# A change to a kernel

A Trainium2 kernel in Tile. Each change is traced through the code before it is run; then its result is given, and at the end why.

## The inputs

From the reference program:

~~~python
D_MODEL = 1024
BATCH = 1
SEQ = 512
DEPTH = 1
GRID_W = 64
D_A = D_MODEL
A_BLOCKS = 16
A_BW = D_A // A_BLOCKS
CONV_W = 4
RG_C = 8.0
N_HEADS = 16
HEAD_DIM = 64
D_B = N_HEADS * HEAD_DIM
WIN_R = 8
WIN_C = 16
IN_SPLITS = (D_A, D_A, D_B, D_B, D_B, D_B, D_MODEL, D_MODEL)
IN_COLS = sum(IN_SPLITS)
EPS = 1e-6
kernel_name = "hybrid_rglru_natten_gated_encoder"
_drawn_inputs = setup_inputs
def setup_inputs(seed: int = 0) -> dict:
    key = jax.random.key(seed)
    ks = jax.random.split(key, 26)
    n = lambda k, shp, s: jax.random.normal(k, shp, jnp.float32) * s
    def lam_init(k):
        a0 = jax.random.uniform(k, (DEPTH, D_A), jnp.float32, 0.9, 0.999)
        u = a0 ** (1.0 / RG_C)
        return jnp.log(u) - jnp.log1p(-u)
    return {
        "x": n(ks[0], (BATCH, SEQ, D_MODEL), 1.0),
        "c": n(ks[1], (BATCH, D_MODEL), 1.0),
        "g_pre": 1.0 + n(ks[2], (DEPTH, D_MODEL), 0.02),
        "w_c": n(ks[3], (DEPTH, D_MODEL, 3 * D_MODEL), D_MODEL ** -0.5),
        "b_c": n(ks[4], (DEPTH, 3 * D_MODEL), 0.02),
        "w_in": n(ks[5], (DEPTH, D_MODEL, IN_COLS), D_MODEL ** -0.5),
        "conv_w": n(ks[6], (DEPTH, CONV_W, D_A), CONV_W ** -0.5),
        "conv_b": n(ks[7], (DEPTH, D_A), 0.02),
        "w_r_f": n(ks[8], (DEPTH, A_BLOCKS, A_BW, A_BW), A_BW ** -0.5),
        "b_r_f": n(ks[9], (DEPTH, D_A), 0.02),
        "w_i_f": n(ks[10], (DEPTH, A_BLOCKS, A_BW, A_BW), A_BW ** -0.5),
        "b_i_f": n(ks[11], (DEPTH, D_A), 0.02),
        "lam_f": lam_init(ks[12]),
        "w_r_b": n(ks[13], (DEPTH, A_BLOCKS, A_BW, A_BW), A_BW ** -0.5),
        "b_r_b": n(ks[14], (DEPTH, D_A), 0.02),
        "w_i_b": n(ks[15], (DEPTH, A_BLOCKS, A_BW, A_BW), A_BW ** -0.5),
        "b_i_b": n(ks[16], (DEPTH, D_A), 0.02),
        "lam_b": lam_init(ks[17]),
        "rpb": n(ks[18], (DEPTH, N_HEADS, 2 * WIN_R - 1, 2 * WIN_C - 1), 0.1),
        "w_pa": n(ks[19], (DEPTH, D_A, D_MODEL), D_A ** -0.5),
        "w_pb": n(ks[20], (DEPTH, D_B, D_MODEL), D_B ** -0.5),
        "w_o": n(ks[21], (DEPTH, D_MODEL, D_MODEL), D_MODEL ** -0.5),
        "g_final": 1.0 + n(ks[22], (D_MODEL,), 0.02),
    }
def setup_inputs(seed=0):
    import zlib
    import numpy as np
    out = dict(_drawn_inputs(seed))
    spreads = {}
    factors = {'g_pre': 3.217,
     'b_r_f': 41.145,
     'b_i_f': 30.907,
     'b_r_b': 44.594,
     'b_i_b': 30.159,
     'rpb': 8.0,
     'g_final': 7.741}
    for name, (base, spread) in spreads.items():
        noise = np.random.default_rng([zlib.crc32(name.encode()), seed]).standard_normal(out[name].shape)
        drawn = base * np.exp(spread * noise) if base else spread * noise
        out[name] = __import__('jax').numpy.asarray(drawn.astype(out[name].dtype))
    for name, factor in factors.items():
        out[name] = (out[name] * factor).astype(out[name].dtype)
    return out
~~~

## The kernel

This version passes the check below.

~~~python
import heapq
import concourse.bass as bass
import concourse.tile as tile
from concourse import mybir
from concourse.masks import make_identity
from concourse._compat import with_exitstack
F32 = mybir.dt.float32
F32R = mybir.dt.float32r
AF = mybir.ActivationFunctionType
ALU = mybir.AluOpType
P = 128
S = 512
D = 1024
KD = D // P
NT = S // P
GW = 64
ROWS = S // GW
NH = 16
RPB_C = 31
RPB_N = 15 * RPB_C
PAD = 16
RPB_L = NH * RPB_N + 2 * PAD
EPS = 1e-6
BIG = 1e30
BLOCKS = [(0, 24, 8), (8, 32, 0), (24, 32, 0), (40, 24, 0)]
class Clock:
    def __init__(self):
        self.now = 0.0
        self.n = 0
        self.heap = []
    def spawn(self, gen, delay=0.0):
        self.n += 1
        heapq.heappush(self.heap, (self.now + delay, self.n, gen))
    def run(self):
        while self.heap and self.heap[0][0] <= self.now:
            _, _, gen = heapq.heappop(self.heap)
            d = next(gen, None)
            if d is not None:
                self.spawn(gen, d)
    def drain(self):
        while self.heap:
            self.now = max(self.now, self.heap[0][0])
            self.run()
@with_exitstack
def layer(ctx, tc, x, par, w_c, bc_gate, w_in, w_blk, rpb, amask, w_pa, w_pb, w_o, g_final, out):
    nc = tc.nc
    cp = ctx.enter_context(tc.tile_pool(name="cp", bufs=1))
    s2 = ctx.enter_context(tc.tile_pool(name="s2", bufs=76))
    wp = ctx.enter_context(tc.tile_pool(name="wp", bufs=3))
    tp = ctx.enter_context(tc.tile_pool(name="tp", bufs=4))
    ps = ctx.enter_context(tc.tile_pool(name="ps", bufs=1, space=bass.MemoryType.PSUM))
    dp = ctx.enter_context(tc.tile_pool(name="dp", bufs=1, space=bass.MemoryType.DRAM))
    ck = Clock()
    cnt = [0]
    def nm(s):
        cnt[0] += 1
        return f"{s}_{cnt[0]}"
    def T2(dt=F32):
        return s2.tile([P, S], dt, tag="s2", name=nm("s2"))
    def bank(tag, bufs):
        return ps.tile([P, 512], F32, tag=tag, name=nm(tag), bufs=bufs)
    def acc():
        return bank("acc", 3)
    def col(name):
        return tp.tile([P, 1], F32, tag=name, name=nm(name), bufs=6)
    def split_lo(eng, lo, src, hi):
        eng.tensor_tensor(lo, src, hi.bitcast(F32), op=ALU.subtract)
    def mm(o, a, b, first, last):
        nc.tensor.matmul(o, a, b, start=first, stop=last)
        n = 1
        for d in b.shape[1:]:
            n *= d
        ck.now += max(n, 256) / 2400.0 + 0.003
    def mm3(o, lh, ll, rh, rl, first, last):
        mm(o, lh, rh, first, False)
        mm(o, lh, rl, False, False)
        mm(o, ll, rh, False, last)
    ident = cp.tile([P, P], F32, name="ident")
    make_identity(nc, ident)
    onesc = cp.tile([P, P], F32, name="onesc")
    nc.gpsimd.memset(onesc, 1.0)
    prm = cp.tile([P, 120], F32, name="prm")
    silc = cp.tile([P, KD], F32, name="silc")
    msk = cp.tile([P, 80], F32, name="msk")
    par_sb = cp.tile([120, P], F32, name="par_sb")
    nc.sync.dma_start(par_sb, par)
    wc4 = w_c[:, 0:2 * D].rearrange("(k p) (s c) -> p k s c", p=P, s=2)
    wc_t, wv_t = {}, {}
    def wc_load(k, q):
        t = wp.tile([P, 4, 2, P], F32, tag="wraw", name=nm("wc"), bufs=5)
        for s in range(2):
            nc.sync.dma_start(t[:, :, s, :], wc4[:, 4 * q:4 * q + 4, s, k * P:(k + 1) * P])
        wc_t[k, q] = t
    def wv_load(k):
        t = wp.tile([P, D], F32, tag=("whi", "wlo")[k % 2], name=nm("wv"), bufs=3)
        nc.sync.dma_start(t, w_in[k * P:(k + 1) * P, 4 * D:5 * D])
        wv_t[k] = t
    xt = []
    for t in range(NT):
        a = wp.tile([P, D], F32, tag=("whi", "wlo")[t % 2], name=nm("xt"), bufs=3)
        nc.sync.dma_start(a, x[t * P:(t + 1) * P, :])
        xt.append(a)
        if t >= 2:
            wc_load(0, t - 2)
    wv_load(0)
    for q in range(2):
        wc_load(1, q)
    wv_load(1)
    pp = bank("pt", 2)
    nc.tensor.transpose(pp[:, :120], par_sb, ident[:120, :120])
    nc.vector.tensor_copy(prm, pp[:, :120])
    nc.scalar.activation(silc, prm[:, 0:8], AF.Sigmoid)
    nc.vector.tensor_tensor(silc, silc, prm[:, 0:8], op=ALU.mult)
    def rstd_of(ssq):
        var = col("var")
        nc.vector.tensor_scalar(var, ssq, 1.0 / D, EPS, op0=ALU.mult, op1=ALU.add)
        sd = col("sd")
        nc.scalar.activation(sd, var, AF.Sqrt)
        r = col("r")
        nc.vector.reciprocal(r, sd)
        q = col("q")
        nc.vector.tensor_tensor(q, r, r, op=ALU.mult)
        nc.vector.scalar_tensor_tensor(q, q, -0.5, var, op0=ALU.mult, op1=ALU.mult)
        r2 = col("r2")
        nc.vector.scalar_tensor_tensor(r2, q, 1.5, r, op0=ALU.add, op1=ALU.mult)
        return r2
    def norm(t):
        ssq = (col("ssq"), col("ssq"))
        junk = (T2(), T2())
        nc.scalar.activation(junk[0], xt[t][:, :512], AF.Square, accum_out=ssq[0])
        nc.vector.tensor_tensor_reduce(out=junk[1], in0=xt[t][:, 512:], in1=xt[t][:, 512:], scale=1.0, scalar=0.0,
                                       op0=ALU.mult, op1=ALU.add, accum_out=ssq[1])
        nc.vector.tensor_tensor(ssq[0], ssq[0], ssq[1], op=ALU.add)
        r = rstd_of(ssq[0])
        nc.vector.tensor_scalar(xt[t], xt[t], r, None, op0=ALU.mult)
    gaccs = {}
    def gemv_ops(k):
        g = [tp.tile([P, 2 * P], F32, tag="gacc", name=nm("gacc"), bufs=6) for _ in range(2)]
        gaccs[k] = g[0]
        for q in range(2):
            for kk in range(4):
                src = wc_t[k, q][:, kk, :, :].rearrange("p s c -> p (s c)")
                sc = silc[:, 4 * q + kk:4 * q + kk + 1]
                t = g[kk % 2]
                if q == 0 and kk < 2:
                    nc.vector.tensor_scalar(t, src, sc, None, op0=ALU.mult)
                else:
                    nc.vector.scalar_tensor_tensor(t, src, sc, t, op0=ALU.mult, op1=ALU.add)
                yield
        nc.vector.tensor_tensor(g[0], g[0], g[1], op=ALU.add)
        yield
    def take(gen, n):
        for _ in range(n):
            next(gen, None)
    gv = [gemv_ops(k) for k in range(KD)]
    for t in range(3):
        norm(t)
    take(gv[0], 4)
    norm(3)
    take(gv[0], 9)
    gp = bank("pt", 2)
    scs, shs = {}, {}
    def gemv_pe(k):
        for s in range(2):
            nc.tensor.matmul(gp[:, 2 * k + s:2 * k + s + 1], gaccs[k][:, s * P:(s + 1) * P], onesc[:, 0:1],
                             start=True, stop=True)
    def modulate(k):
        sc = col("sc")
        nc.vector.tensor_scalar(sc, gp[:, 2 * k + 1:2 * k + 2], prm[:, 24 + k:25 + k], 1.0, op0=ALU.add, op1=ALU.add)
        sh = col("sh")
        nc.vector.tensor_tensor(sh, gp[:, 2 * k:2 * k + 1], prm[:, 16 + k:17 + k], op=ALU.add)
        nc.vector.tensor_tensor(sc, sc, prm[:, 8 + k:9 + k], op=ALU.mult)
        scs[k], shs[k] = sc, sh
    hh, hl = {}, {}
    vh, vl = {}, {}
    xT = {}
    def v_split(k):
        for n in range(2):
            src = wv_t[k][:, n * 512:(n + 1) * 512]
            vh[k, n], vl[k, n] = T2(F32R), T2(F32R)
            nc.scalar.copy(vh[k, n], src)
            split_lo(nc.gpsimd, vl[k, n], src, vh[k, n])
    def h_hi(k):
        nc.scalar.activation(xT[k], xT[k], AF.Identity, bias=shs[k], scale=scs[k])
        hh[k] = T2(F32R)
        nc.scalar.copy(hh[k], xT[k])
    def h_lo(k):
        hl[k] = T2(F32R)
        split_lo(nc.vector, hl[k], xT[k], hh[k])
    def x_transpose(k):
        xp = bank(("s", "acc")[k % 2], (2, 3)[k % 2])
        for t in range(NT):
            nc.tensor.transpose(xp[:, t * P:(t + 1) * P], xt[t][:, k * P:(k + 1) * P], ident)
        xT[k] = T2()
        nc.scalar.copy(xT[k], xp)
    x_transpose(0)
    gemv_pe(0)
    modulate(0)
    h_hi(0)
    h_lo(0)
    v_split(0)
    for k in range(1, KD):
        x_transpose(k)
    VU = [(0, t) for t in range(NT)] + [(1, t) for t in range(NT)]
    NV = 7
    vps = {}
    for u, tag, bufs in zip(VU, ("acc", "acc", "acc", "s", "s", "pv", "pt"), (3, 3, 3, 2, 2, 1, 2)):
        vps[u] = bank(tag, bufs)
    def vmm(u, k):
        n, t = u
        ts = slice(t * P, (t + 1) * P)
        mm3(vps[u], hh[k][:, ts], hl[k][:, ts], vh[k, n], vl[k, n], k == 0, k == KD - 1)
    vscr = dp.tile([2, S, D], F32, name="vscr")
    def vout(u):
        n, t = u
        hi = T2(F32R)
        lo = T2(F32R)
        nc.scalar.copy(hi, vps[u])
        split_lo(nc.vector, lo, vps[u], hi)
        for s, a in ((0, hi), (1, lo)):
            nc.sync.dma_start(vscr[s, t * P:(t + 1) * P, n * 512:(n + 1) * 512], a.bitcast(F32))
    jobs = []
    for i in range(KD):
        jobs += [(w_in, 2 * D + i * P, nc.gpsimd), (w_in, 3 * D + i * P, nc.gpsimd)]
    for i in range(0, KD, 2):
        jobs += [(w_in, c * D + j * P, (nc.vector if c == 5 else nc.gpsimd)) for c in (0, 1, 5) for j in (i, i + 1)]
    for i in range(KD):
        jobs += [(w_in, 7 * D + i * P, nc.gpsimd), (w_pb, i * P, nc.vector),
                 (w_in, 6 * D + i * P, nc.gpsimd), (w_pa, i * P, nc.vector)]
    loaded, split, done = [], [], [0]
    def wahead(nl, ns):
        while len(loaded) < min(len(jobs), nl):
            w, c0, eng = jobs[len(loaded)]
            raw = wp.tile([P, KD, P], F32, tag="wraw", name=nm("wraw"), bufs=5)
            nc.sync.dma_start(raw, w[:, c0:c0 + P].rearrange("(k p) c -> p k c", p=P))
            loaded.append(raw)
        while len(split) < min(len(jobs), ns):
            raw, eng = loaded[len(split)], jobs[len(split)][2]
            hi = wp.tile([P, KD, P], F32R, tag="whi", name=nm("whi"), bufs=3)
            nc.scalar.copy(hi, raw)
            lo = wp.tile([P, KD, P], F32R, tag="wlo", name=nm("wlo"), bufs=3)
            split_lo(eng, lo, raw, hi)
            split.append((hi, lo))
    def proj(w, c0, rh, rl):
        n = done[0]
        assert jobs[n][0] is w and jobs[n][1] == c0
        done[0] += 1
        wahead(n + 4, n + 2)
        hi, lo = split[n]
        o = acc()
        for k in range(KD):
            mm3(o, hi[:, k, :], lo[:, k, :], rh[k], rl[k], k == 0, k == KD - 1)
            ck.run()
        return o
    H = (slice(0, 64), slice(64, 128))
    tok = lambda t: t.rearrange("p (r b c) -> p b r c", b=4, c=16)
    def bias_of(pr):
        raw = T2().rearrange("p (h f) -> p h f", h=2)
        base = RPB_L - 1 - (PAD + 2 * pr * RPB_N + RPB_C * (ROWS - 1) + 7 + 255)
        for h in range(2):
            src = bass.AP(rpb.tensor, rpb.offset + base - h * RPB_N, [[RPB_C, ROWS], [1, 16], [1, 256]])
            nc.sync.dma_start(raw[:, h, :], src)
        return raw
    def bias_ops(raw, res):
        part = list(raw.ap)[0]
        for v0, w, m0 in ((0, 32, 0), (8, 24, 32), (0, 24, 56)):
            nb = T2().rearrange("p (h f) -> p h f", h=2)
            res.append(nb)
            mv = msk[:, m0:m0 + w].unsqueeze(1).to_broadcast([P, ROWS, w])
            for h in range(2):
                view = bass.AP(raw.tensor, raw.offset + h * 256 + 255 - v0, [part, [-RPB_C, ROWS], [-1, w]])
                nc.gpsimd.tensor_tensor(nb[:, h, :ROWS * w].rearrange("p (r c) -> p r c", c=w), mv, view, op=ALU.subtract)
                yield
    nbs = {}
    take(gv[1], 3)
    for k in range(KD):
        if k + 2 < KD:
            for q in range(2):
                wc_load(k + 2, q)
            wv_load(k + 2)
        elif k == KD - 2:
            nc.sync.dma_start(msk, amask)
            raw0 = bias_of(0)
            wahead(2, 0)
        else:
            nbs[0] = []
            take(bias_ops(raw0, nbs[0]), 6)
            wahead(3, 1)
        for m, u in enumerate(VU[:NV]):
            vmm(u, k)
            if m == 0 and k + 1 < KD:
                v_split(k + 1)
            if m == 2 and k + 1 < KD:
                take(gv[k + 1], 9)
                gemv_pe(k + 1)
                modulate(k + 1)
                h_hi(k + 1)
                if k + 2 < KD:
                    take(gv[k + 2], 3)
                h_lo(k + 1)
    vt = {}
    def load_v(n):
        for b, (kc0, w, _) in enumerate(BLOCKS):
            for j in range(2):
                for s in range(2):
                    a = T2(F32R)
                    src = vscr[s].rearrange("(r c) d -> r c d", c=GW)[4 * j:4 * j + 4, kc0:kc0 + w, n * 512:(n + 1) * 512]
                    nc.sync.dma_start(a[:4 * w, :].bitcast(F32), src)
                    vt[n, b, j, s] = a
    for u in VU[:NV]:
        vout(u)
    u = VU[NV]
    vps[u] = bank("pt", 2)
    for k in range(KD):
        vmm(u, k)
        if k == 2:
            wahead(4, 2)
            load_v(0)
    ck.spawn(iter([vout(u)]))
    yatt = []
    hhl, hll = [hh[k] for k in range(KD)], [hl[k] for k in range(KD)]
    hhq, hlq = [tok(t) for t in hhl], [tok(t) for t in hll]
    def q_post(o, qa):
        for h in range(2):
            nc.scalar.activation(qa[h][H[h], :], o[H[h], :], AF.Copy, scale=-0.125)
        for h in range(2):
            nc.vector.scalar_tensor_tensor(qa[h][H[1 - h], :], o[H[h], :], -0.125, qa[h][H[h], :].bitcast(F32),
                                           op0=ALU.mult, op1=ALU.subtract)
        yield
    def k_post(o, ka, kb):
        for h in range(2):
            nc.scalar.copy(ka[h][H[h], :], o[H[h], :])
            nc.sync.dma_start(ka[h][H[1 - h], :].bitcast(F32), ka[h][H[h], :].bitcast(F32))
        for h in range(2):
            split_lo(nc.vector, kb[h][H[h], :], o[H[h], :], ka[h][H[h], :])
            nc.sync.dma_start(kb[h][H[1 - h], :].bitcast(F32), kb[h][H[h], :].bitcast(F32))
        yield
    def block(pr, b, qa, ka, kb, nbt, yt):
        n, off = pr // 4, (pr % 4) * P
        kc0, w, _ = BLOCKS[b]
        nk = ROWS * w
        sp = ps.tile([P, 2, 256], F32, tag="s", name=nm("sp"), bufs=2)
        nb = nbt[(1, 0, 0, 2)[b]]
        pe = T2().rearrange("p (h f) -> p h f", h=2)
        mn = [col("mn") for _ in range(2)]
        sm = [col("sum") for _ in range(2)]
        for h in range(2):
            qv = qa[h][:, b * P:(b + 1) * P]
            for i, kt in enumerate((ka, kb)):
                kv = kt[h].rearrange("p (r c) -> p r c", c=GW)[:, :, kc0:kc0 + w]
                mm(sp[:, h, :nk], qv, kv, i == 0, i == 1)
        for h in range(2):
            nc.vector.tensor_tensor_reduce(out=pe[:, h, :nk], in0=sp[:, h, :nk], in1=nb[:, h, :nk], scale=1.0,
                                           scalar=3e38, op0=ALU.add, op1=ALU.min, accum_out=mn[h])
        yield 0.8
        for h in range(2):
            nc.scalar.activation(pe[:, h, :nk], pe[:, h, :nk], AF.Exp, bias=mn[h], scale=-1.0, accum_out=sm[h])
        yield 1.3
        for h in range(2):
            rc = col("rc")
            nc.vector.reciprocal(rc, sm[h])
            nc.vector.tensor_scalar(pe[:, h, :nk], pe[:, h, :nk], rc, None, op0=ALU.mult)
        yield 1.5
        pt = ps.tile([P, 2, 2, P], F32, tag="pt", name=nm("ptp"), bufs=2)
        for h in range(2):
            for j in range(2):
                nc.tensor.transpose(pt[:4 * w, j, h, :], pe[:, h, j * 4 * w:(j + 1) * 4 * w], ident)
                ck.now += 0.109
        yield 0.4
        ph, pl = (T2(F32R).rearrange("p (j h q) -> p j h q", j=2, h=2) for _ in range(2))
        nc.scalar.copy(ph[:4 * w], pt[:4 * w])
        split_lo(nc.vector, pl[:4 * w], pt[:4 * w], ph[:4 * w])
        yield 2.0
        pv = ps.tile([P, 2, P], F32, tag="pv", name=nm("pvp"), bufs=1)
        for j in range(2):
            a = [vt[n, b, j, s][:4 * w, off:off + P] for s in range(2)]
            mm3(pv, a[0], a[1], ph[:4 * w, j], pl[:4 * w, j], j == 0, j == 1)
        yield 0.9
        for h in range(2):
            dst = yt[H[h], :].rearrange("p (r c) -> p r c", c=GW)[:, :, 16 * b:16 * b + 16]
            nc.vector.tensor_copy(dst, pv[H[h], h, :].rearrange("p (r c) -> p r c", c=16))
    def next_bias(pr):
        raw = bias_of(pr)
        yield 3.0
        nbs[pr] = []
        for _ in bias_ops(raw, nbs[pr]):
            yield 0.6
    lam = prm[:, 104:120]
    lt = [cp.tile([P, 16], F32, name=f"lt{i}") for i in range(5)]
    ab, ee, ss, s_2, pol = lt
    nc.vector.scalar_tensor_tensor(ab, lam, -1.0, lam, op0=ALU.mult, op1=ALU.max)
    nc.scalar.activation(ee, ab, AF.Exp, scale=-1.0)
    nc.vector.tensor_scalar(ss, ee, 2.0, None, op0=ALU.add)
    nc.vector.reciprocal(ss, ss)
    nc.vector.tensor_tensor(ss, ss, ee, op=ALU.mult)
    nc.vector.tensor_tensor(s_2, ss, ss, op=ALU.mult)
    nc.vector.tensor_scalar(pol, s_2, 1.0 / 19, 1.0 / 17, op0=ALU.mult, op1=ALU.add)
    for m in (15, 13, 11, 9, 7, 5, 3, 1):
        nc.vector.tensor_tensor(pol, pol, s_2, op=ALU.mult)
        nc.vector.tensor_scalar(pol, pol, 1.0 / m, None, op0=ALU.add)
    nc.vector.tensor_tensor(pol, pol, ss, op=ALU.mult)
    nc.vector.tensor_scalar(ab, lam, -1.0, 0.0, op0=ALU.mult, op1=ALU.max)
    sp8 = cp.tile([P, 16], F32, name="sp8")
    nc.vector.scalar_tensor_tensor(sp8, pol, 2.0, ab, op0=ALU.mult, op1=ALU.add)
    nc.vector.tensor_scalar(sp8, sp8, 8.0, None, op0=ALU.mult)
    sp8n = cp.tile([P, 16], F32, name="sp8n")
    nc.vector.tensor_scalar(sp8n, sp8, -1.0, None, op0=ALU.mult)
    for pr in range(8):
        qa, ka, kb = ((T2(F32R), T2(F32R)) for _ in range(3))
        if pr:
            ck.spawn(next_bias(pr), 6.0)
        if pr == 4:
            load_v(1)
        ck.spawn(q_post(proj(w_in, 2 * D + pr * P, hhq, hlq), qa), 0.1)
        ck.spawn(k_post(proj(w_in, 3 * D + pr * P, hhl, hll), ka, kb), 0.1)
        if pr == 0:
            nbt = nbs[0]
        else:
            nbt = nbs[pr]
        yt = T2()
        yatt.append(yt)
        for b in range(4):
            ck.spawn(block(pr, b, qa, ka, kb, nbt, yt), 5.0 + 4.0 * b)
    gw = {}
    def load_gates(q):
        raws = []
        for g in range(4):
            raw = T2().rearrange("p (t c) -> p t c", t=4)
            nc.gpsimd.memset(raw, 0.0)
            for e in range(2):
                src = w_blk[g, 8 * q:8 * q + 8].rearrange("(t e) i j -> e i t j", e=2)[e]
                nc.sync.dma_start(raw[e * 64:(e + 1) * 64, :, e * 64:(e + 1) * 64], src)
            raws.append(raw)
            yield 1.0
        for g in range(4):
            hi, lo = T2(F32R), T2(F32R)
            rf = raws[g].rearrange("p t c -> p (t c)")
            nc.scalar.copy(hi, rf)
            split_lo(nc.gpsimd, lo, rf, hi)
            for t in range(4):
                gw[g, 4 * q + t] = (hi[:, t * P:(t + 1) * P], lo[:, t * P:(t + 1) * P])
            yield 1.0
    yah, yal, ybh, ybl = {}, {}, {}, {}
    st = {}
    def xa_post(i, o, wait):
        xc = T2()
        nc.scalar.activation(xc, o, AF.Identity, bias=prm[:, 64 + i:65 + i], scale=prm[:, 48 + i:49 + i])
        for j, dd in ((0, -2), (1, -1), (3, 1)):
            wcol = prm[:, 32 + 8 * j + i:33 + 8 * j + i]
            a, b = (xc[:, -dd:], o[:, :dd]) if dd < 0 else (xc[:, :-dd], o[:, dd:])
            nc.vector.scalar_tensor_tensor(a, b, wcol, a, op0=ALU.mult, op1=ALU.add)
        yield 2.6
        xh, xl = T2(F32R), T2(F32R)
        nc.scalar.copy(xh, xc)
        split_lo(nc.vector, xl, xc, xh)
        yield wait
        ri = []
        for g in range(4):
            gp = bank(("s", "pt")[g % 2], 2)
            wh, wl = gw[g, i]
            mm3(gp, wh, wl, xh, xl, True, True)
            yield 0.1
            a = T2()
            nc.scalar.activation(a, gp, AF.Sigmoid, bias=prm[:, 72 + 8 * g + i:73 + 8 * g + i])
            ri.append(a)
        st[i, "ri"] = ri
        yield 2.0
        for g in (1, 3):
            nc.gpsimd.tensor_tensor(ri[g], ri[g], xc, op=ALU.mult)
    def silu(z, res, key):
        t = T2()
        nc.scalar.activation(t, z, AF.Sigmoid)
        nc.vector.tensor_tensor(t, z, t, op=ALU.mult)
        res[key] = t
        yield
    def zb_post(i, z):
        t = T2()
        nc.scalar.activation(t, z, AF.Sigmoid)
        nc.vector.tensor_tensor(t, z, t, op=ALU.mult)
        nc.vector.tensor_tensor(t, t, yatt[i], op=ALU.mult)
        yield 1.6
        ybh[i], ybl[i] = T2(F32R), T2(F32R)
        nc.scalar.copy(ybh[i], t)
        split_lo(nc.vector, ybl[i], t, ybh[i])
    def recur(tiles):
        dec = {}
        for i in tiles:
            for d in range(2):
                r, ig = st[i, "ri"][2 * d:2 * d + 2]
                c = 8 * d + i
                a, a2 = T2(), T2()
                nc.scalar.activation(a, r, AF.Exp, scale=sp8n[:, c:c + 1])
                nc.scalar.activation(r, r, AF.Tanh, scale=sp8[:, c:c + 1])
                yield 1.1
                nc.vector.tensor_tensor(a2, a, a, op=ALU.mult)
                nc.vector.scalar_tensor_tensor(r, a2, 1.0, r, op0=ALU.add, op1=ALU.mult)
                dec[i, d] = (a, a2, r, ig)
        yield 1.0
        for i in tiles:
            hs = []
            for d in range(2):
                a, u, gq, ig = dec[i, d]
                nc.scalar.activation(gq, gq, AF.Sqrt)
                yield 0.6
                nc.vector.tensor_tensor(u, gq, ig, op=ALU.mult)
                f = (lambda t: t) if d == 0 else (lambda t: t[:, ::-1])
                nc.vector.tensor_tensor_scan(f(ig), f(a), f(u), initial=0.0, op0=ALU.mult, op1=ALU.add)
                hs.append(ig)
            nc.gpsimd.tensor_tensor(hs[0], hs[0], hs[1], op=ALU.add)
            st[i, "h"] = hs[0]
        for i in tiles:
            yield 1.8
            y = st[i, "z"]
            nc.vector.tensor_tensor(y, y, st[i, "h"], op=ALU.mult)
            yah[i], yal[i] = T2(F32R), T2(F32R)
            nc.scalar.copy(yah[i], y)
            split_lo(nc.vector, yal[i], y, yah[i])
        for i in tiles:
            del st[i, "ri"], st[i, "h"], st[i, "z"]
    for g in range(4):
        tiles = (2 * g, 2 * g + 1)
        if g % 2 == 0:
            ck.spawn(load_gates(g // 2), 0.0)
        for m, i in enumerate(tiles):
            ck.spawn(xa_post(i, proj(w_in, i * P, hhl, hll), 5.5 - 2.0 * m), 0.1)
        for i in tiles:
            ck.spawn(silu(proj(w_in, D + i * P, hhl, hll), st, (i, "z")), 0.1)
        for i in tiles:
            ck.spawn(zb_post(i, proj(w_in, 5 * D + i * P, hhl, hll)), 0.1)
        ck.spawn(recur(tiles), 0.2)
    gate, gfin = [], []
    def gate_row():
        g = (T2(), T2())
        for kk in range(KD):
            for n in range(2):
                wr = T2()
                nc.sync.dma_start(wr, w_c[kk * P:(kk + 1) * P, 2 * D + n * 512:2 * D + (n + 1) * 512])
                yield 2.0
                if kk == 0:
                    nc.vector.tensor_scalar(g[n], wr, silc[:, 0:1], None, op0=ALU.mult)
                else:
                    nc.vector.scalar_tensor_tensor(g[n], wr, silc[:, kk:kk + 1], g[n], op0=ALU.mult, op1=ALU.add)
        for n in range(2):
            o = bank("pt", 2)
            yield 1.0
            nc.tensor.matmul(o, onesc, g[n], start=True, stop=True)
            ck.now += 0.86
            bcg = T2()
            nc.sync.dma_start(bcg, bc_gate[n * 512:(n + 1) * 512].partition_broadcast(P))
            nc.vector.tensor_tensor(bcg, o, bcg, op=ALU.add)
            gate.append(bcg)
            gf = T2()
            nc.sync.dma_start(gf, g_final[n * 512:(n + 1) * 512].partition_broadcast(P))
            gfin.append(gf)
    mh, ml = {}, {}
    woh, wol = {}, {}
    def sig_post(o, t):
        nc.scalar.activation(t, o, AF.Sigmoid)
        yield
    def mul_post(o, t):
        nc.vector.tensor_tensor(t, t, o, op=ALU.mult)
        yield
    def merge_post(i, o, t, t0):
        nc.vector.tensor_tensor(t, t, o, op=ALU.mult)
        nc.vector.tensor_tensor(t, t, t0, op=ALU.add)
        yield 1.3
        mh[i], ml[i] = T2(F32R), T2(F32R)
        nc.scalar.copy(mh[i], t)
        split_lo(nc.vector, ml[i], t, mh[i])
    def load_wo():
        for n in range(2):
            for k in range(KD):
                raw = wp.tile([P, 512], F32, tag="wraw", name=nm("wo"), bufs=5)
                nc.sync.dma_start(raw, w_o[k * P:(k + 1) * P, n * 512:(n + 1) * 512])
                yield 2.2
                woh[k, n], wol[k, n] = T2(F32R), T2(F32R)
                nc.scalar.copy(woh[k, n], raw)
                split_lo(nc.vector, wol[k, n], raw, woh[k, n])
    order = [range(KD)]
    for i in range(KD):
        if i == 0:
            ck.spawn(gate_row(), 8.0)
        if i == KD - 1:
            ck.spawn(load_wo(), 10.0)
        ts = []
        for w, gc, rh, rl in ((w_pb, 7 * D, ybh, ybl), (w_pa, 6 * D, yah, yal)):
            t = T2()
            ts.append(t)
            ck.spawn(sig_post(proj(w_in, gc + i * P, hhl, hll), t), 0.1)
            o = proj(w, i * P, rh, rl)
            if len(ts) == 1:
                ck.spawn(mul_post(o, t), 0.1)
            else:
                ck.spawn(merge_post(i, o, t, ts[0]), 0.1)
    yo, sq = {}, {}
    def epi(t, c0, w, o, last):
        n = c0 // 512
        gs = slice(c0 - n * 512, c0 - n * 512 + w)
        ts = slice(t * P, (t + 1) * P)
        xres, y = T2()[:, :w], T2()[:, :w]
        nc.sync.dma_start(xres, x[ts, c0:c0 + w])
        yield 0.1
        nc.vector.tensor_tensor(y, o, gate[n][:, gs], op=ALU.mult)
        nc.vector.tensor_tensor(y, y, xres, op=ALU.add)
        ssq = col("ssqo")
        nc.scalar.activation(xres, y, AF.Square, accum_out=ssq)
        if t in sq:
            nc.vector.tensor_tensor(ssq, ssq, sq[t], op=ALU.add)
        sq[t] = ssq
        yo.setdefault(t, []).append((c0, w, y))
        if not last:
            nc.vector.tensor_tensor(y, y, gfin[n][:, gs], op=ALU.mult)
            return
        r = rstd_of(ssq)
        for m, (c, wd, y) in enumerate(reversed(yo[t])):
            if m == 0:
                nc.vector.scalar_tensor_tensor(y, y, r, gfin[n][:, gs], op0=ALU.mult, op1=ALU.mult)
            elif m == 1:
                nc.scalar.activation(y, y, AF.Copy, scale=r)
            else:
                nc.vector.tensor_scalar(y, y, r, None, op0=ALU.mult)
            nc.sync.dma_start(out[ts, c:c + wd], y)
    pos = [acc(), acc(), acc(), bank("pv", 1)]
    for k in range(KD):
        while (k, 0) not in woh or k not in mh:
            ck.now += 0.2
            ck.run()
        for t in range(NT):
            ts = slice(t * P, (t + 1) * P)
            mm3(pos[t], mh[k][:, ts], ml[k][:, ts], woh[k, 0], wol[k, 0], k == 0, k == KD - 1)
            ck.run()
    for t in range(NT):
        ck.spawn(epi(t, 0, 512, pos[t], False), 0.7 * t)
    for t in range(NT):
        ts = slice(t * P, (t + 1) * P)
        for h in range(1 + (t == NT - 1)):
            w = 256 if t == NT - 1 else 512
            cs = slice(h * 256, h * 256 + w)
            o = bank(("s", "pt")[t % 2], 2)
            for k in range(KD):
                while (k, 1) not in woh:
                    ck.now += 0.2
                    ck.run()
                mm3(o[:, :w], mh[k][:, ts], ml[k][:, ts], woh[k, 1][:, cs], wol[k, 1][:, cs], k == 0, k == KD - 1)
                ck.run()
            ck.spawn(epi(t, 512 + h * 256, w, o[:, :w], t < NT - 1 or h == 1), 0.0)
    ck.drain()
    prev = {}
    for ins in nc.cur_bb.bb.instructions:
        if ins.engine in prev:
            tc.add_manual_dep(ins, prev[ins.engine].name,
                              mybir.DependencyInfo(mybir.DependencyClass.NoSync, mybir.DependencyReason.DATA),
                              reason="order")
        prev[ins.engine] = ins
_OUT_SHAPE = (1, S, D)
def _mask():
    import numpy as np
    i = np.arange(16)[:, None]
    v = np.arange(32)[None, :]
    inner = (v - i >= 0) & (v - i <= 15)
    kc = np.arange(24)[None, :]
    lo = np.maximum(i - 8, 0)
    left = (kc >= lo) & (kc <= lo + 15)
    hi = np.minimum(i, 8)
    right = (kc >= hi) & (kc <= hi + 15)
    ok = np.concatenate([inner, left, right], axis=1)
    return np.tile(np.where(ok, 0.0, BIG).astype(np.float32), (ROWS, 1))
def kernel(**inputs):
    import numpy as np
    import concourse.bacc as _bacc
    from concourse.bass_utils import run_bass_kernel_spmd as _run
    a = {k: np.ascontiguousarray(v) for k, v in inputs.items()}
    f = lambda n: a[n].reshape(-1)
    par = np.concatenate([
        f("c"), f("g_pre"), f("b_c")[:2 * D], f("conv_w"), f("conv_b"),
        f("b_r_f"), f("b_i_f"), f("b_r_b"), f("b_i_b"), f("lam_f"), f("lam_b"),
    ]).reshape(120, P)
    pad = np.zeros((1, PAD), np.float32)
    arrays = {
        "x": a["x"].reshape(S, D),
        "par": par,
        "w_c": a["w_c"].reshape(D, 3 * D),
        "bc_gate": f("b_c")[2 * D:].copy(),
        "w_in": a["w_in"].reshape(D, 8 * D),
        "w_blk": np.stack([a[n].reshape(16, 64, 64) for n in ("w_r_f", "w_i_f", "w_r_b", "w_i_b")]),
        "rpb": np.concatenate([pad, f("rpb")[None, ::-1], pad], axis=1),
        "amask": _mask(),
        "w_pa": a["w_pa"].reshape(D, D),
        "w_pb": a["w_pb"].reshape(D, D),
        "w_o": a["w_o"].reshape(D, D),
        "g_final": f("g_final"),
    }
    nc = _bacc.Bacc("TRN2", target_bir_lowering=False, num_devices=1)
    feed, args = {}, []
    for n, v in arrays.items():
        v = np.ascontiguousarray(v)
        feed[f"in_{n}_dram"] = v
        args.append(nc.dram_tensor(f"in_{n}_dram", v.shape, mybir.dt.from_np(v.dtype), kind="ExternalInput").ap())
    args.append(nc.dram_tensor("out_0_dram", (S, D), F32, kind="ExternalOutput").ap())
    with tile.TileContext(nc) as tc:
        layer(tc, *args)
    r = _run(nc, [feed], core_ids=[0])
    return r.results[0]["out_0_dram"].reshape(_OUT_SHAPE)
~~~

## The check

Each version is built for the chip and then run in the instruction-level simulator with its race detector on. The run must end, and the outputs must be finite and agree with the reference within bounds. A version can fail by a data race, a semaphore race, a deadlock, NaN or inf, wrong values, a read of memory that it has not written, or a refusal by the build. The simulator fills memory that was never written with NaN and refuses most reads of bytes that still belong to an earlier tile. Tile gives a tile its slot at its first write; tiles of one tag take their slots in the order in which the code first writes them, while other ready work may be reordered; a deadlock over slots is found when the kernel is built.

## Change 1, to the kernel above

~~~diff
--- before.py
+++ after.py
@@ -79,6 +79,8 @@
     make_identity(nc, ident)
     onesc = cp.tile([P, P], F32, name="onesc")
     nc.gpsimd.memset(onesc, 1.0)
+    epsc = cp.tile([P, 1], F32, name="epsc")
+    nc.gpsimd.memset(epsc, EPS)
     prm = cp.tile([P, 120], F32, name="prm")
     silc = cp.tile([P, KD], F32, name="silc")
     msk = cp.tile([P, 80], F32, name="msk")
@@ -111,28 +113,23 @@
     nc.vector.tensor_copy(prm, pp[:, :120])
     nc.scalar.activation(silc, prm[:, 0:8], AF.Sigmoid)
     nc.vector.tensor_tensor(silc, silc, prm[:, 0:8], op=ALU.mult)
-    def rstd_of(ssq):
-        var = col("var")
+    def rstd_of(ssq, n=1):
+        sd = tp.tile([P, n], F32, tag="sd", name=nm("sd"), bufs=6)
+        nc.scalar.activation(sd, ssq, AF.Sqrt, bias=epsc, scale=1.0 / D)
+        var = tp.tile([P, n], F32, tag="var", name=nm("var"), bufs=6)
         nc.vector.tensor_scalar(var, ssq, 1.0 / D, EPS, op0=ALU.mult, op1=ALU.add)
-        sd = col("sd")
-        nc.scalar.activation(sd, var, AF.Sqrt)
-        r = col("r")
+        r = tp.tile([P, n], F32, tag="r", name=nm("r"), bufs=6)
         nc.vector.reciprocal(r, sd)
-        q = col("q")
+        q = tp.tile([P, n], F32, tag="q", name=nm("q"), bufs=6)
         nc.vector.tensor_tensor(q, r, r, op=ALU.mult)
         nc.vector.scalar_tensor_tensor(q, q, -0.5, var, op0=ALU.mult, op1=ALU.mult)
-        r2 = col("r2")
+        r2 = tp.tile([P, n], F32, tag="r2", name=nm("r2"), bufs=6)
         nc.vector.scalar_tensor_tensor(r2, q, 1.5, r, op0=ALU.add, op1=ALU.mult)
         return r2
-    def norm(t):
-        ssq = (col("ssq"), col("ssq"))
-        junk = (T2(), T2())
-        nc.scalar.activation(junk[0], xt[t][:, :512], AF.Square, accum_out=ssq[0])
-        nc.vector.tensor_tensor_reduce(out=junk[1], in0=xt[t][:, 512:], in1=xt[t][:, 512:], scale=1.0, scalar=0.0,
-                                       op0=ALU.mult, op1=ALU.add, accum_out=ssq[1])
-        nc.vector.tensor_tensor(ssq[0], ssq[0], ssq[1], op=ALU.add)
-        r = rstd_of(ssq[0])
-        nc.vector.tensor_scalar(xt[t], xt[t], r, None, op0=ALU.mult)
+    def squares(t, qa, qd):
+        nc.scalar.activation(T2(), xt[t][:, :512], AF.Square, accum_out=qa)
+        nc.vector.tensor_tensor_reduce(out=T2(), in0=xt[t][:, 512:], in1=xt[t][:, 512:], scale=1.0, scalar=0.0,
+                                       op0=ALU.mult, op1=ALU.add, accum_out=qd)
     gaccs = {}
     def gemv_ops(k):
         g = [tp.tile([P, 2 * P], F32, tag="gacc", name=nm("gacc"), bufs=6) for _ in range(2)]
@@ -153,11 +150,22 @@
         for _ in range(n):
             next(gen, None)
     gv = [gemv_ops(k) for k in range(KD)]
+    qa3, qd3 = (tp.tile([P, 3], F32, tag="ssq3", name=nm("ssq3"), bufs=2) for _ in range(2))
     for t in range(3):
-        norm(t)
+        squares(t, qa3[:, t:t + 1], qd3[:, t:t + 1])
+    nc.vector.tensor_tensor(qa3, qa3, qd3, op=ALU.add)
+    r3 = rstd_of(qa3, 3)
+    nc.vector.tensor_scalar(xt[0], xt[0], r3[:, 0:1], None, op0=ALU.mult)
+    nc.scalar.activation(xt[1], xt[1], AF.Copy, scale=r3[:, 1:2])
     take(gv[0], 4)
-    norm(3)
+    qa1, qd1 = col("ssq"), col("ssq")
+    squares(3, qa1, qd1)
+    nc.vector.tensor_tensor(qa1, qa1, qd1, op=ALU.add)
+    r1 = rstd_of(qa1)
+    nc.scalar.activation(xt[2], xt[2], AF.Copy, scale=r3[:, 2:3])
+    nc.vector.tensor_scalar(xt[3][:, :P], xt[3][:, :P], r1, None, op0=ALU.mult)
     take(gv[0], 9)
+    nc.vector.tensor_scalar(xt[3][:, P:], xt[3][:, P:], r1, None, op0=ALU.mult)
     gp = bank("pt", 2)
     scs, shs = {}, {}
     def gemv_pe(k):
@@ -210,7 +218,7 @@
         n, t = u
         ts = slice(t * P, (t + 1) * P)
         mm3(vps[u], hh[k][:, ts], hl[k][:, ts], vh[k, n], vl[k, n], k == 0, k == KD - 1)
-    vscr = dp.tile([2, S, D], F32, name="vscr")
+    vscr = dp.tile([4, S, 2, 256], F32, name="vscr")
     def vout(u):
         n, t = u
         hi = T2(F32R)
@@ -218,15 +226,16 @@
         nc.scalar.copy(hi, vps[u])
         split_lo(nc.vector, lo, vps[u], hi)
         for s, a in ((0, hi), (1, lo)):
-            nc.sync.dma_start(vscr[s, t * P:(t + 1) * P, n * 512:(n + 1) * 512], a.bitcast(F32))
+            nc.sync.dma_start(vscr[2 * n:2 * n + 2, t * P:(t + 1) * P, s, :].rearrange("g t c -> t g c"),
+                              a.bitcast(F32).rearrange("p (g c) -> p g c", g=2))
     jobs = []
     for i in range(KD):
         jobs += [(w_in, 2 * D + i * P, nc.gpsimd), (w_in, 3 * D + i * P, nc.gpsimd)]
     for i in range(0, KD, 2):
         jobs += [(w_in, c * D + j * P, (nc.vector if c == 5 else nc.gpsimd)) for c in (0, 1, 5) for j in (i, i + 1)]
-    for i in range(KD):
-        jobs += [(w_in, 7 * D + i * P, nc.gpsimd), (w_pb, i * P, nc.vector),
-                 (w_in, 6 * D + i * P, nc.gpsimd), (w_pa, i * P, nc.vector)]
+    MERGE = [(0, 0), (1, 0), (0, 1), (1, 1)] + [(i, c) for i in range(2, KD) for c in range(2)]
+    for i, c in MERGE:
+        jobs += [(w_in, (7 - c) * D + i * P, nc.gpsimd), ((w_pb, w_pa)[c], i * P, nc.vector)]
     loaded, split, done = [], [], [0]
     def wahead(nl, ns):
         while len(loaded) < min(len(jobs), nl):
@@ -293,20 +302,21 @@
             if m == 2 and k + 1 < KD:
                 take(gv[k + 1], 9)
                 gemv_pe(k + 1)
+                if k + 2 < KD:
+                    take(gv[k + 2], 2)
                 modulate(k + 1)
                 h_hi(k + 1)
                 if k + 2 < KD:
-                    take(gv[k + 2], 3)
+                    take(gv[k + 2], 2)
                 h_lo(k + 1)
     vt = {}
-    def load_v(n):
+    def load_v(g):
         for b, (kc0, w, _) in enumerate(BLOCKS):
             for j in range(2):
-                for s in range(2):
-                    a = T2(F32R)
-                    src = vscr[s].rearrange("(r c) d -> r c d", c=GW)[4 * j:4 * j + 4, kc0:kc0 + w, n * 512:(n + 1) * 512]
-                    nc.sync.dma_start(a[:4 * w, :].bitcast(F32), src)
-                    vt[n, b, j, s] = a
+                a = T2(F32R)
+                src = vscr[g].rearrange("(r c) s d -> r c (s d)", c=GW)[4 * j:4 * j + 4, kc0:kc0 + w, :]
+                nc.sync.dma_start(a[:4 * w, :].bitcast(F32), src)
+                vt[g, b, j] = a
     for u in VU[:NV]:
         vout(u)
     u = VU[NV]
@@ -336,7 +346,7 @@
             nc.sync.dma_start(kb[h][H[1 - h], :].bitcast(F32), kb[h][H[h], :].bitcast(F32))
         yield
     def block(pr, b, qa, ka, kb, nbt, yt):
-        n, off = pr // 4, (pr % 4) * P
+        off = (pr % 2) * P
         kc0, w, _ = BLOCKS[b]
         nk = ROWS * w
         sp = ps.tile([P, 2, 256], F32, tag="s", name=nm("sp"), bufs=2)
@@ -360,7 +370,7 @@
             rc = col("rc")
             nc.vector.reciprocal(rc, sm[h])
             nc.vector.tensor_scalar(pe[:, h, :nk], pe[:, h, :nk], rc, None, op0=ALU.mult)
-        yield 1.5
+        yield 2.0
         pt = ps.tile([P, 2, 2, P], F32, tag="pt", name=nm("ptp"), bufs=2)
         for h in range(2):
             for j in range(2):
@@ -370,10 +380,10 @@
         ph, pl = (T2(F32R).rearrange("p (j h q) -> p j h q", j=2, h=2) for _ in range(2))
         nc.scalar.copy(ph[:4 * w], pt[:4 * w])
         split_lo(nc.vector, pl[:4 * w], pt[:4 * w], ph[:4 * w])
-        yield 2.0
+        yield 3.0
         pv = ps.tile([P, 2, P], F32, tag="pv", name=nm("pvp"), bufs=1)
         for j in range(2):
-            a = [vt[n, b, j, s][:4 * w, off:off + P] for s in range(2)]
+            a = [vt[pr // 2, b, j][:4 * w, s * 256 + off:s * 256 + off + P] for s in range(2)]
             mm3(pv, a[0], a[1], ph[:4 * w, j], pl[:4 * w, j], j == 0, j == 1)
         yield 0.9
         for h in range(2):
@@ -403,14 +413,16 @@
     sp8 = cp.tile([P, 16], F32, name="sp8")
     nc.vector.scalar_tensor_tensor(sp8, pol, 2.0, ab, op0=ALU.mult, op1=ALU.add)
     nc.vector.tensor_scalar(sp8, sp8, 8.0, None, op0=ALU.mult)
+    sp4 = cp.tile([P, 16], F32, name="sp4")
+    nc.vector.tensor_scalar(sp4, sp8, 0.5, None, op0=ALU.mult)
     sp8n = cp.tile([P, 16], F32, name="sp8n")
     nc.vector.tensor_scalar(sp8n, sp8, -1.0, None, op0=ALU.mult)
     for pr in range(8):
         qa, ka, kb = ((T2(F32R), T2(F32R)) for _ in range(3))
         if pr:
             ck.spawn(next_bias(pr), 6.0)
-        if pr == 4:
-            load_v(1)
+        if pr in (1, 3, 5):
+            load_v(pr // 2 + 1)
         ck.spawn(q_post(proj(w_in, 2 * D + pr * P, hhq, hlq), qa), 0.1)
         ck.spawn(k_post(proj(w_in, 3 * D + pr * P, hhl, hll), ka, kb), 0.1)
         if pr == 0:
@@ -420,7 +432,7 @@
         yt = T2()
         yatt.append(yt)
         for b in range(4):
-            ck.spawn(block(pr, b, qa, ka, kb, nbt, yt), 5.0 + 4.0 * b)
+            ck.spawn(block(pr, b, qa, ka, kb, nbt, yt), (9.0 if pr == 0 else 5.5) + 4.0 * b)
     gw = {}
     def load_gates(q):
         raws = []
@@ -486,26 +498,25 @@
         dec = {}
         for i in tiles:
             for d in range(2):
-                r, ig = st[i, "ri"][2 * d:2 * d + 2]
+                r = st[i, "ri"][2 * d]
                 c = 8 * d + i
-                a, a2 = T2(), T2()
+                a = T2()
                 nc.scalar.activation(a, r, AF.Exp, scale=sp8n[:, c:c + 1])
-                nc.scalar.activation(r, r, AF.Tanh, scale=sp8[:, c:c + 1])
+                nc.scalar.activation(r, r, AF.Tanh, scale=sp4[:, c:c + 1])
+                dec[i, d] = a
                 yield 1.1
-                nc.vector.tensor_tensor(a2, a, a, op=ALU.mult)
-                nc.vector.scalar_tensor_tensor(r, a2, 1.0, r, op0=ALU.add, op1=ALU.mult)
-                dec[i, d] = (a, a2, r, ig)
-        yield 1.0
         for i in tiles:
-            hs = []
             for d in range(2):
-                a, u, gq, ig = dec[i, d]
-                nc.scalar.activation(gq, gq, AF.Sqrt)
+                r, u = st[i, "ri"][2 * d:2 * d + 2]
+                a = dec[i, d]
+                nc.scalar.activation(r, r, AF.Sqrt)
                 yield 0.6
-                nc.vector.tensor_tensor(u, gq, ig, op=ALU.mult)
+                nc.vector.scalar_tensor_tensor(r, a, 1.0, r, op0=ALU.add, op1=ALU.mult)
+                nc.vector.tensor_tensor(u, u, r, op=ALU.mult)
                 f = (lambda t: t) if d == 0 else (lambda t: t[:, ::-1])
-                nc.vector.tensor_tensor_scan(f(ig), f(a), f(u), initial=0.0, op0=ALU.mult, op1=ALU.add)
-                hs.append(ig)
+                nc.vector.tensor_tensor_scan(f(r), f(a), f(u), initial=0.0, op0=ALU.mult, op1=ALU.add)
+                yield 1.0
+            hs = st[i, "ri"][0], st[i, "ri"][2]
             nc.gpsimd.tensor_tensor(hs[0], hs[0], hs[1], op=ALU.add)
             st[i, "h"] = hs[0]
         for i in tiles:
@@ -554,6 +565,7 @@
             gfin.append(gf)
     mh, ml = {}, {}
     woh, wol = {}, {}
+    xres = {}
     def sig_post(o, t):
         nc.scalar.activation(t, o, AF.Sigmoid)
         yield
@@ -572,38 +584,40 @@
             for k in range(KD):
                 raw = wp.tile([P, 512], F32, tag="wraw", name=nm("wo"), bufs=5)
                 nc.sync.dma_start(raw, w_o[k * P:(k + 1) * P, n * 512:(n + 1) * 512])
-                yield 2.2
+                yield 1.5
                 woh[k, n], wol[k, n] = T2(F32R), T2(F32R)
                 nc.scalar.copy(woh[k, n], raw)
                 split_lo(nc.vector, wol[k, n], raw, woh[k, n])
-    order = [range(KD)]
-    for i in range(KD):
-        if i == 0:
-            ck.spawn(gate_row(), 8.0)
-        if i == KD - 1:
-            ck.spawn(load_wo(), 10.0)
-        ts = []
-        for w, gc, rh, rl in ((w_pb, 7 * D, ybh, ybl), (w_pa, 6 * D, yah, yal)):
-            t = T2()
-            ts.append(t)
-            ck.spawn(sig_post(proj(w_in, gc + i * P, hhl, hll), t), 0.1)
-            o = proj(w, i * P, rh, rl)
-            if len(ts) == 1:
-                ck.spawn(mul_post(o, t), 0.1)
-            else:
-                ck.spawn(merge_post(i, o, t, ts[0]), 0.1)
+    ts = {}
+    def half(i, c):
+        w, gc, rh, rl = ((w_pb, 7 * D, ybh, ybl), (w_pa, 6 * D, yah, yal))[c]
+        t = ts[i, c] = T2()
+        ck.spawn(sig_post(proj(w_in, gc + i * P, hhl, hll), t), 0.1)
+        o = proj(w, i * P, rh, rl)
+        if c == 0:
+            ck.spawn(mul_post(o, t), 0.1)
+        else:
+            ck.spawn(merge_post(i, o, t, ts[i, 0]), 0.1)
+    ck.spawn(gate_row(), 20.0)
+    for i, c in MERGE:
+        if (i, c) == MERGE[-2]:
+            ck.spawn(load_wo(), 8.0)
+            for t in range(NT):
+                for n in range(2):
+                    xres[t, n] = T2()
+                    nc.sync.dma_start(xres[t, n], x[t * P:(t + 1) * P, n * 512:(n + 1) * 512])
+        half(i, c)
     yo, sq = {}, {}
     def epi(t, c0, w, o, last):
         n = c0 // 512
         gs = slice(c0 - n * 512, c0 - n * 512 + w)
         ts = slice(t * P, (t + 1) * P)
-        xres, y = T2()[:, :w], T2()[:, :w]
-        nc.sync.dma_start(xres, x[ts, c0:c0 + w])
+        xr, y = xres[t, n][:, gs], T2()[:, :w]
         yield 0.1
         nc.vector.tensor_tensor(y, o, gate[n][:, gs], op=ALU.mult)
-        nc.vector.tensor_tensor(y, y, xres, op=ALU.add)
+        nc.vector.tensor_tensor(y, y, xr, op=ALU.add)
         ssq = col("ssqo")
-        nc.scalar.activation(xres, y, AF.Square, accum_out=ssq)
+        nc.scalar.activation(xr, y, AF.Square, accum_out=ssq)
         if t in sq:
             nc.vector.tensor_tensor(ssq, ssq, sq[t], op=ALU.add)
         sq[t] = ssq
~~~

### Trace

1. Hunks in order.
- `epsc` [P,1] and `sp4` [P,16] are new in `cp`; `ssq3` is a new `tp` tag.
- `rstd_of` takes width n; `norm` becomes `squares`, with batched statistics.
- `vscr` becomes [4,S,2,256]. `vout`, `load_v` and the `vt` keys follow.
- `MERGE` reorders `jobs` and the merge loop.
- The gemv take counts change from 3 to 2+2.
- `block` delays change: 1.5→2.0 and 2.0→3.0. The spawn offset becomes 9.0 (pr 0) or 5.5.
- `recur` uses half-argument tanh and scans into `r`.
- `gate_row` and `load_wo` timing changes, and `xres` is loaded early into eight s2 tiles.

2. Space, with 32-byte slots assumed for the small tiles. s2 is 76·2048=155648. wp is 11·4096=45056. gacc is 6144, twelve small tags of six make 2304, and cp is about 2816, for 211968 in all. The additions are 32+64+64=160, giving 212128 against about 208 KiB. It fits.

3. Norm. `sd` is sqrt(ssq/D+EPS) through `bias=epsc`, which gpsimd memsets first. The Newton step still uses `var`. Column t of `qa3`/`qd3` is written for t=0..2 before the add. xt[0], xt[1], xt[2] and both parts of xt[3] are scaled before `x_transpose(0)`. Values hold.

4. Gemv. Before `take(gv[k+1], 9)` four operations have run, all q=0, and they read `wc_t[k+1,0]` loaded at the top of the trip before. Closed.

5. V layout. For n=1, t=3, `vout` writes groups 2 and 3, and column 256g+c lands at [g,tok,s,c]. `load_v(g)` reads (s d), so hi is at `off` and lo at 256+`off`. pr=5 gives g=2, off=128, i.e. column 640=5·128. Groups load at pr 1, 3 and 5 for pr 2, 4 and 6. Group 0 needs only n=0 units, already traced. Closed.

6. Recurrence. With a=e^-x, tanh(x/2)=(1-a)/(1+a), so (1+a)·sqrt(tanh(x/2)) is sqrt(1-a²). `sp4` is half of `sp8`. u is multiplied by r before the scan overwrites r. Values are right.

7. Merge. Jobs (7-c)·D then w_pb or w_pa match `half`. The last recur finishes about 17.5 us after its spawn, while w_pa first runs after about 26 us, so `yah[7]` exists. The first woh/wol pair arrives near 9.5 us, after most yb tiles have had their last traced reader. No slot cycle there.

8. Question: do the new block delays keep the single `pv` bank free of a cycle? `pv` has `bufs=1` and is held from its matmuls over `yield 0.9` to the vector copy. The closing loop chains every engine in trace order through `add_manual_dep`. So if a second pv is traced inside a hold, no vector instruction traced before the first copy may need PE work traced after the second pv.

9. Run the clock, with 0 after pr 0's K projection. One projection k-step is 3·0.21633=0.649. A block start adds 0.4387, its transposes 0.436, its pv 0.658. Pr 0 blocks (A0..A3) start at 9, 13, 17, 21. Pr 1's sixteen steps plus A0's start (run at 9.086) end at 10.823, so pr 1 blocks (B0..B3) are due at 16.323, 20.323, 24.323, 28.323.

10. Pr 2's Q projection.
- A0 normalises at 12.770 (due 12.123, just missed at 12.121), so its transposes are due 14.770.
- At 13.419 A1 starts. At 15.156 A1's exp and A0's transposes run, now 15.592. At 16.241 A0's split runs, pv due 19.240.
- At 16.889 B0 starts (17.328), A1 normalises (transposes due 19.328), A2 starts (17.767).

11. Pr 2's K projection.
- 18.416: B0 exp. 19.065: A2 exp.
- 19.714: A0 pv (20.372), A1 transposes (20.808), B0 normalises (transposes due 22.808), B1 starts (21.246), A2 normalises (due 23.246), A3 starts (21.685), A1 split (pv due 24.685), A0 copy. No second pv is traced inside this hold.
- 22.334: B1 exp.
- 22.983: A3 exp, B0 transposes (23.419), A2 transposes (23.855), B1 normalises (due 25.855), B0 split (pv due 26.855).
- 24.504: A2 split (pv due 27.504), A3 normalises (due 26.504), B2 starts (24.943), A1 pv (25.601, copy due 26.501).

12. The seventh step reaches 26.250. B2 exp runs, then B1 transposes (26.686), A1 copy, and A3 transposes (27.122). B0 pv is due 26.855 and runs, now 27.780, with its copy due 28.680. B1 split follows. A2 pv, due 27.504, is traced next, now 28.438, while B0's bank is still held. A3 split and B2's normalisation follow. B3's start is due 28.323, below 28.438, and precedes B0's copy at 28.680.

13. The resulting order is:
- PE: B0 pv, A2 pv, B3 `mm(sp...)`.
- Vector: B3 `tensor_tensor_reduce(... in0=sp ...)`, then B0 `tensor_copy(dst, pv...)`.

A2's first pv write needs B0's bank released, hence B0's copy. That copy stands behind B3's reduce on vector. The reduce reads B3's scores, whose matmuls stand behind A2's pv on PE. The cycle closes, and a NoSync order edge cannot be scheduled around.

14. Could another slot break it? The eight PSUM banks are acc 3, s 2, pt 2, pv 1, so no spare pv exists. B3's start has 0.115 us of margin against the clock, far above rounding.

15. Weighing: arithmetic, layout and s2 occupancy hold. The order cycle over the pv bank between A2, B3 and B0 is fixed by the trace and should be met while the kernel is built. The forecast is a deadlock; the remaining doubt is a slip in the hand-run clock.

Verdict before the run: it deadlocks (chance of passing: 14 in 100).

### Result

The version deadlocked.

~~~text
DeadlockException: Deadlock detected!
Tile pvp_323_1322 (needed by I-1323, InstMatmult from kernel.py::69) is waiting for a slot of tag 'pv' of pool 'ps' (bufs=1); all of that tag's slots are held by pvp_320_1311.
If the tiles on a line above must be live at the same time, raise bufs= for their tag or give some of them another tag.
  line 714, in kernel: with tile.TileContext(nc) as tc:
~~~

## Trying a fix

Steps 12 and 13 found it. `pvp_320_1311` is block B0's `pv` tile; `pvp_323_1322` is A2's, whose matmul I-1323 waits for the only slot. Names 321 and 322 fit B1's `ph` and `pl`. A repair must stop a second `pv` being traced inside a hold.

~~~diff
--- before.py
+++ after.py
@@ -386,5 +386,4 @@
             a = [vt[pr // 2, b, j][:4 * w, s * 256 + off:s * 256 + off + P] for s in range(2)]
             mm3(pv, a[0], a[1], ph[:4 * w, j], pl[:4 * w, j], j == 0, j == 1)
-        yield 0.9
         for h in range(2):
             dst = yt[H[h], :].rearrange("p (r c) -> p r c", c=GW)[:, :, 16 * b:16 * b + 16]
~~~

The copies out of `pv` are now traced directly behind its matmuls, so neither another block's `pv` nor B3's reduce can come between, whatever the delays. The copies never advance `ck.now`, so the other events keep their times, and no tile or byte is added. The remaining risk is a second cycle hidden by this one, over `pt` or `s`, whose tiles are still held across yields, or over s2 in the merge phase. Chance of passing: 76 in 100.

The patched version passed the check.

The run confirms that tracing the copies directly behind the `pv` matmuls removes the deadlock. It says nothing of how close `pt` and `s` come to a cycle, and the patched version was not run on a chip. The try asked for more than is needed when it said that a repair must stop a second `pv` being traced inside a hold: it is enough that no work between them closes a cycle. The patch cures the fault. It gives up the 0.9 gap in every block, so later vector work stands behind copies that wait for the `pv` matmuls.

## Why change 1 failed

The rule is in the code: `add_manual_dep` chains each engine in trace order, so a second tile of a `bufs=1` tag may be traced before the first tile's last reader only if nothing which that reader must wait for, the earlier work on its own engine included, needs work behind the second tile's first write. Before the change, with the offsets `5.0 + 4.0 * b` and the shorter yields, the kernel was built, so no such cycle arose. Which delay edit alone breaks it was not run.

On a chip. The build stops while the instructions are being ordered, so no program exists and nothing reaches a chip.

The trace in hindsight. The forecast was right, and for the true cause. Steps 8 to 13 decided it, and they hold. The order with exactly one split between the two `pv` tiles fits the tile names in the message. The pass of the patched version, which leaves every delay of the change in place, bears out that the hold across `yield 0.9` was the weak point. The pass also shows that no slot cycle over s2, which step 7 looked for, arises in the patched version. The result settles the doubt over the hand-run clock in step 15.

To carry over. When a change alters delays of interleaved generators whose instructions are then chained per engine in trace order, replay the clock for each tag whose slots are reused. Check that no tile that needs an earlier tile's slot is traced before that earlier tile's last reader, with work between them that closes a cycle across engines. With `bufs=1` the second tile already needs the first's slot.
